# A change to a kernel

A Trainium2 kernel in Tile. Each change is traced through the code before it is run; then its result is given, and at the end why.

## The inputs

From the reference program:

~~~python
D_MODEL = 2048
BATCH = 1
SEQ = 256
DEPTH = 1
PLE_DIM = 256
MIX_WIDTH = D_MODEL
N_HEADS = 8
QK_NOPE_DIM = 128
QK_ROPE_DIM = 64
V_HEAD_DIM = 128
QK_HEAD_DIM = QK_NOPE_DIM + QK_ROPE_DIM
Q_LORA = 512
KV_LORA = 256
ATTN_WIDTH = N_HEADS * V_HEAD_DIM
ROPE_THETA = 10000.0
Q_BLOCK = 128
SSM_WIDTH = MIX_WIDTH - ATTN_WIDTH
SSM_GROUP = 16
SSM_GROUPS = SSM_WIDTH // SSM_GROUP
SSM_STATE = 64
DT_MIN = 1e-3
DT_MAX = 1e-1
N_IN = Q_LORA + KV_LORA + QK_ROPE_DIM + SSM_WIDTH
D_FF = int(math.ceil((8 * D_MODEL / 3) / 256) * 256)
EPS = 1e-6
kernel_name = "hybrid_mla_s5_parallel_heads"
_first_inputs = setup_inputs
_narrow_inputs = setup_inputs
~~~

The reference program's inputs, by name, type and shape:

~~~text
x: float32 [1, 256, 2048]
p: float32 [1, 1, 256, 256]
positions: int32 [1, 256]
g_mix_norm: float32 [1, 2048]
w_in: float32 [1, 2048, 1856]
g_q_lora: float32 [1, 512]
w_uq: float32 [1, 512, 1536]
g_kv_lora: float32 [1, 256]
w_ukv: float32 [1, 256, 2048]
g_q_head: float32 [1, 192]
g_k_head: float32 [1, 192]
lam_re: float32 [1, 64, 64]
lam_im: float32 [1, 64, 64]
log_dt: float32 [1, 64]
b_re: float32 [1, 64, 64, 16]
b_im: float32 [1, 64, 64, 16]
c_re: float32 [1, 64, 16, 64]
c_im: float32 [1, 64, 16, 64]
d_skip: float32 [1, 64, 16]
w_glu: float32 [1, 1024, 1024]
b_glu: float32 [1, 1024]
g_out_attn: float32 [1, 1024]
g_out_ssm: float32 [1, 1024]
w_o: float32 [1, 2048, 2048]
g_ffn_norm: float32 [1, 2048]
w_gate: float32 [1, 2048, 5632]
w_up: float32 [1, 2048, 5632]
w_down: float32 [1, 5632, 2048]
g_ple_norm: float32 [1, 2048]
w_ple_gate: float32 [1, 2048, 2048]
w_ple_proj: float32 [1, 256, 2048]
~~~

## The kernel

This version passes the check below. Parts that the changes do not touch are left out, as marked.

~~~python
import math
from collections import deque
from contextlib import ExitStack
import numpy as np
import concourse.bass as bass
import concourse.tile as tile
from concourse import mybir
from concourse._compat import with_exitstack
F32 = mybir.dt.float32
F32R = mybir.dt.float32r
I32 = mybir.dt.int32
AF = mybir.ActivationFunctionType
ALU = mybir.AluOpType
AX = mybir.AxisListType
D = 2048
TOK = 256
# ... lines 17 to 31 left out
C_MASK, C_MEXP, C_A8 = 0, 128, 384
N_C = 392
class Slots:
    def __init__(self, pool, tags):
        self.pool, self.free, self.own = pool, deque(tags), {}
    def try_get(self, shape, name, dtype=F32):
        if not self.free:
            return None
        tag = self.free.popleft()
        t = self.pool.tile(shape, dtype, tag=tag, name=name)
        self.own[id(t)] = (tag, t)
        return t
    def held(self):
        return [x[1].tensor.name for x in self.own.values()]
    def get(self, shape, name, dtype=F32):
        n = 0
        while True:
            t = self.try_get(shape, name, dtype)
            if t is not None:
                return t
            n += 1
            if n > 2000:
                raise RuntimeError(f"no slot for {name}: {self.held()}")
            yield None
    def get_n(self, n, shape, name, dtype=F32):
        k = 0
        while len(self.free) < n:
            k += 1
            if k > 2000:
                raise RuntimeError(f"no {n} slots for {name}: {self.held()}")
            yield None
        return [self.try_get(shape, name, dtype) for _ in range(n)]
    def put(self, *ts):
        for t in ts:
            tag, _ = self.own.pop(id(t))
            self.free.append(tag)
class Sched:
    SLACK = 2.5
    def __init__(self):
        self.tasks, self.flags = [], set()
        self.pe = self.dve = self.act = 0.0
    def add(self, gen, prio=1):
        if prio == 0:
            for v in gen:
                if v is None:
                    break
            else:
                return
        self.tasks.append([prio, gen])
        self.tasks.sort(key=lambda x: x[0])
    def room(self):
        return self.dve < self.pe + self.SLACK and self.act < self.pe + self.SLACK
    def step(self):
        self.dve = max(self.dve, self.pe - 3.0)
        self.act = max(self.act, self.pe - 3.0)
        for item in list(self.tasks):
            while item[0] == 0 or self.room():
                try:
                    v = next(item[1])
                except StopIteration:
                    self.tasks.remove(item)
                    break
                if v is None:
                    break
    def until(self, flag):
        n = 0
        while flag not in self.flags:
            self.step()
            self.pe += 1.0
            n += 1
            if n > 2000:
                raise RuntimeError(f"{flag} never comes")
class Weights:
    RAW, PART = 3, 4
# ... lines 106 to 112 stand in the diff
            ids.append(len(self.chunks))
            self.chunks.append((w, k, c0, n))
        return ids
    def load_to(self, i):
        while self.n_dma <= min(i, len(self.chunks) - 1):
            w, k, c0, n = self.chunks[self.n_dma]
            t = self.pool.tile([128, 2, n], F32, tag="raw", bufs=self.RAW, name="w_raw")
            self.nc.sync.dma_start(
                out=t, in_=w[k * 128:(k + 2) * 128, c0:c0 + n].rearrange("(k p) n -> p k n", p=128)
            )
            self.raw[self.n_dma] = t
            self.n_dma += 1
            for out, in_ in self.extra.pop(self.n_dma, ()):
                self.nc.sync.dma_start(out=out, in_=in_)
    def split_to(self, i):
        while self.n_split <= min(i, len(self.chunks) - 1):
# ... lines 129 to 134 stand in the diff
            self.nc.vector.tensor_tensor(out=lo, in0=raw, in1=hi.bitcast(F32), op=ALU.subtract)
            s = self.sched
            s.act += 2 * n * 0.83e-3 + 0.19
            s.dve = max(s.dve + 2 * n * 1.05e-3 + 0.06, s.act)
            self.part[self.n_split] = (hi, lo, s.dve)
            self.n_split += 1
    def take(self, i):
        self.split_to(i + self.PART - 1)
        self.load_to(i + self.PART - 1 + self.RAW)
        hi, lo, t = self.part.pop(i)
        self.sched.pe = max(self.sched.pe, t)
        return hi, lo
@with_exitstack
# ... lines 148 to 154 stand in the diff
    nc = tc.nc
    V, A, T = nc.vector, nc.scalar, nc.tensor
    big = ctx.enter_context(tc.tile_pool(name="big", bufs=1))
    wts = ctx.enter_context(tc.tile_pool(name="wts", bufs=1))
    con = ctx.enter_context(tc.tile_pool(name="con", bufs=1))
    sml = ctx.enter_context(tc.tile_pool(name="sml", bufs=2))
# ... lines 161 to 168 stand in the diff
    blk = {}
    blk["zq"] = W.block(w_in, 0, 16, 0, 512)
    blk["zkv"] = W.block(w_in, 0, 16, 512, 320)
    blk["uq"], blk["ukv"] = [], []
    for g in range(2):
# ... lines 174 to 187 stand in the diff
        while True:
            t = S.try_get(shape, name, dtype)
            if t is not None:
                return t
            sched.step()
            sched.pe += 1.0
            n += 1
            if n > 2000:
                raise RuntimeError(f"no slot for {name}: {S.held()}")
    def wait_n(n, shape, name, dtype=F32):
        return [wait_get(shape, name, dtype) for _ in range(n)]
    gc = con.tile([128, N_G], F32, name="gc")
    ident = con.tile([128, 128], F32, name="ident")
    id_r = con.tile([128, 128], F32R, name="id_r")
    mask_r = con.tile([128, 128], F32R, name="mask_r")
    ones = con.tile([128, 1], F32, name="ones")
    half_pi = con.tile([128, 1], F32, name="half_pi")
    gqk = con.tile([128, 1], F32, name="gqk")
    b_half = con.tile([128, 8], F32, name="b_half")
    g_os = con.tile([128, 8], F32, name="g_os")
    def stat(name, *dims):
        return con.tile([128, *dims], F32, name=name)
    rx, rx2, fq, fq2, fk, fk2 = (stat(n, 2) for n in ("rx", "rx2", "fq", "fq2", "fk", "fk2"))
    r_a, r_s, r_f, r_p = (stat(n, 2) for n in ("r_a", "r_s", "r_f", "r_p"))
    ss_z, ss_kv, ss_kr = (stat(n, 2) for n in ("ss_z", "ss_kv", "ss_kr"))
    ss_x = stat("ss_x", 2, 2)
    ss_f, ss_p = stat("ss_f", 4, 2), stat("ss_p", 4, 2)
    ss_qk = stat("ss_qk", 2, 2, NH)
    s_qk = stat("s_qk", 2, 2, NH)
    kr_s = stat("kr_s", 2, NH)
# ... lines 218 to 225 left out
        return any(a.tensor.name.startswith(("acc", "pp_")) for a in aps)
    def tt(o, a, b, op=ALU.mult):
        V.tensor_tensor(out=o, in0=a, in1=b, op=op)
        sched.dve += size(o) * 1.05e-3 + 0.1
    def ts(o, a, s1, s2=None, op0=ALU.mult, op1=ALU.add):
        V.tensor_scalar(out=o, in0=a, scalar1=s1, scalar2=s2, op0=op0, **({} if s2 is None else {"op1": op1}))
        sched.dve += size(o) * 0.55e-3 + 0.1
# ... lines 233 to 235 left out
    def act(o, i, f, **k):
        A.activation(out=o, in_=i, func=f, **k)
        sched.act += size(o) * 0.83e-3 + 0.19 + 0.09 * sum(n in k for n in ("accum_out",))
    def mm(o, a, b, start, stop):
        T.matmul(out=o, lhsT=a, rhs=b, start=start, stop=stop)
    def small(n):
        sched.pe += n
# ... lines 243 to 248 left out
        for _ in range(3):
# ... lines 250 to 252 left out
    def split(hi, lo, src, g=None):
        if g is None:
            act(hi, src, AF.Copy)
            tt(lo, src, hi.bitcast(F32), ALU.subtract)
        else:
            act(hi, src, AF.Copy, scale=g)
            stt(lo, src, g, hi.bitcast(F32), ALU.mult, ALU.subtract)
    def transpose(o, i, idt=None):
        T.transpose(out=o, in_=i, identity=ident if idt is None else idt)
        small(0.11)
    def chunk(cid, accs, lhs, first, last):
        w, k, c0, n = W.chunks[cid]
        wh, wl = W.take(cid)
        for kk in range(2):
# ... lines 267 to 273 left out
    def accs2():
        return [psa.tile([128, 512], F32, tag="acc", bufs=4, name="acc") for _ in range(2)]
    def block(ids, lhs, need=None):
        accs = accs2()
        for i, cid in enumerate(ids):
            if need is not None:
                need(W.chunks[cid][1])
            chunk(cid, accs, lhs, i == 0, i == len(ids) - 1)
        return accs
    def pp_get(name):
        return PP.get([128, 512], "pp_" + name)
    def quarter(pt, i):
        return pt[:, i * 128:i * 128 + 128]
    def splits(*items):
        for hi, lo, src, g in items:
            if g is None:
                act(hi, src, AF.Copy)
            else:
                act(hi, src, AF.Copy, scale=g)
        yield None
        for hi, lo, src, g in items:
            if g is None:
                tt(lo, src, hi.bitcast(F32), ALU.subtract)
            else:
                stt(lo, src, g, hi.bitcast(F32), ALU.mult, ALU.subtract)
    st = {}
    def s5_params():
# ... lines 301 to 345 left out
        act(cm, cm, AF.Sin, scale=-1.0, bias=half_pi)
# ... lines 347 to 380 left out
        dtab = dram.tile([2, 128, 128], F32, name="dtab")
        nc.gpsimd.dma_start(out=dtab.rearrange("r p n -> p r n"), in_=tab)
        yield None
        keep = yield from S.get([128, 3, 256], "keep")
        ta, tb, mg4 = (keep[:, i] for i in range(3))
        f4, f8 = lr[:, :32], lr[:, 32:64]
        kk = mg1
        ts(f4, rm[:, 224:256], INV_2PI)
        ts(f8, f4, 8.0, MAGIC, ALU.mult, ALU.add)
        ts(f8, f8, -MAGIC, None, ALU.add)
        stt(f8, f4, 8.0, f8, ALU.mult, ALU.subtract)
        V.tensor_copy(mg4[:, 0:32], mgm[:, 224:256])
        for f, t in ((f8, ta), (f4, tb)):
            t_ = t.rearrange("p (g a) -> p g a", a=8)
            tt(t_, f[:, :, None].to_broadcast([128, 32, 8]), a8c[:, None, :].to_broadcast([128, 32, 8]))
            ts(kk, t, MAGIC, -MAGIC, ALU.add, ALU.add)
            tt(t, t, kk, ALU.subtract)
        st["keep"] = keep
        yield 1
        bc = st["c2"]
        cr2, ci2 = (bc[:, i].rearrange("p (g h) -> p g h", h=16) for i in range(2))
        pw = [q[:, 128:256].rearrange("p (l g) -> p g l", l=4)[:, :, :, None] for q in (prr, pri)]
        et = yield from S.get([128, 1024], "et")
# ... lines 404 to 419 stand in the diff
            yield 1
            tt(f1, crb, ai)
            yield 1
            tt(f0, f0, e, ALU.subtract)
            yield 1
            tt(e, cib, ar)
            yield 1
            tt(f1, f1, e, ALU.add)
            yield 1
        st["F"] = ff
        bb = yield from S.get_n(2, [128, 32, 32], "bb")
        for b_ in bb:
            nc.gpsimd.memset(b_, 0.0)
        br2, bi2 = (st["b2"][:, i].rearrange("p (g h) -> p g h", h=16) for i in range(2))
        cb = [c[:, 128:160, None].to_broadcast([128, 32, 16]) for c in (cre, cim)]
        e0, e1 = (et[:, 512 * i:512 * i + 512].rearrange("p (g h) -> p g h", h=16) for i in range(2))
# ... lines 436 to 438 left out
        for s in range(2):
            p = slice(64 * s, 64 * s + 64)
            tt(bb[0][p, :, 16 * s:16 * s + 16], e0[p], e1[p], ALU.subtract)
# ... lines 442 to 445 left out
        for s in range(2):
            p = slice(64 * s, 64 * s + 64)
            stt(bb[1][p, :, 16 * s:16 * s + 16], e0[p], -1.0, e1[p], ALU.mult, ALU.subtract)
        yield 1
        S.put(st["b2"], bc, st["cs"], *ws)
        sched.flags.add("params")
        kp = yield from pp_get("k")
        for g in range(32):
            rho, i = g // 16, g % 16
            ih, i8 = i // 8, i % 8
# ... lines 456 to 462 stand in the diff
                yield 1
        yield None
        kv = kp.rearrange("p (i e) -> p i e", i=8)
        ks = yield from S.get([128, 8, 64], "ks")
        act(ks, kv, AF.Copy)
        yield None
        tt(ks[:, :, 0:16], ks[:, :, 0:16], ddt, ALU.add)
        PP.put(kp)
        nc.gpsimd.dma_start(out=kflat[:, :, 48:112], in_=ks)
        S.put(ks, pr, *bb)
        yield 1
        ee = []
        for ih in range(2):
            tre, tim, bre, bim, ere = yield from S.get_n(5, [128, 1024], "e")
            for i, t in enumerate((bre, bim)):
                nc.gpsimd.dma_start(out=t, in_=bE[:, i, ih * 1024:ih * 1024 + 1024])
            for i, t in enumerate((tre, tim)):
                src = bass.AP(tensor=dtab.tensor, offset=dtab.offset + i * 16384 + ih * 1024,
                              ap=[[2048, 8], [0, 16], [1, 1024]])
                nc.gpsimd.dma_start(out=t, in_=src)
# ... lines 483 to 487 left out
            tt(et, tim, bim)
# ... lines 489 to 491 left out
            tt(ere, ere, et, ALU.subtract)
# ... lines 493 to 498 left out
            ee.append((ere, tre))
        st["E"] = ee
        S.put(et)
        mt = yield from S.get_n(2, [128, 8, 2, 64], "mt")
        KS = 8 * 112
        for rho in range(2):
            for ih in range(2):
                for s in range(2):
                    off = ((ih * 2 + rho) * 2 + s) * 16 * KS
                    src = bass.AP(tensor=kpad.tensor, offset=kpad.offset + off,
                                  ap=[[16, 4], [KS, 16], [112, 8], [1, 64]])
                    nc.gpsimd.dma_start(out=mt[ih][64 * rho:64 * rho + 64, :, s, :], in_=src)
        st["M"] = mt
        yield 1
    def rot_tables():
        while "keep" not in st:
            yield None
        ta, tb, mg4 = (st["keep"][:, i] for i in range(3))
        ta, tb = (t.rearrange("p (g a) -> p g a", a=8) for t in (ta, tb))
        rot = []
        for rho in range(2):
            g = slice(16 * rho, 16 * rho + 16)
            cf, sf, dc = yield from S.get_n(3, [128, 1024], "rot")
            d3 = dc.rearrange("p (g c) -> p g c", c=64)
            act(d3, mg4[:, 16 * rho:16 * rho + 16, None].to_broadcast([128, 16, 64]), AF.Copy)
            tt(sf.rearrange("p (g a b) -> p g a b", a=8, b=8), ta[:, g, :, None].to_broadcast([128, 16, 8, 8]),
               tb[:, g, None, :].to_broadcast([128, 16, 8, 8]), ALU.add)
            yield 1
            ts(cf, sf, MAGIC, -MAGIC, ALU.add, ALU.add)
# ... lines 528 to 533 left out
            rot.append((cf, sf, dc))
        yield None
        for cf, sf, dc in rot:
            act(cf, cf, AF.Sin, scale=-SIN_SCALE, bias=half_pi)
            yield 1
            act(sf, sf, AF.Sin, scale=SIN_SCALE)
# ... lines 540 to 580 stand in the diff
            pr_ = slice(64 * rho, 64 * rho + 64)
            cf, sf, dc = rot[rho]
            wre, wim = yield from S.get_n(2, [128, 1024], "w")
            wv.append((wre, wim))
            for iq in range(4):
                pv = yield from pp_get("v")
                for i4 in range(4):
                    i = 4 * iq + i4
                    for s in range(2):
                        for r in range(2):
                            T.matmul(out=pv[64 * s:64 * s + 64, r * 256 + i4 * 64:r * 256 + i4 * 64 + 64],
                                     lhsT=ee[i // 8][r][pr_, (i % 8) * 128 + s * 64:(i % 8) * 128 + s * 64 + 64],
                                     rhs=um[s][pr_, i, :], start=True, stop=True, tile_position=(64 * rho, 64 * s))
                small(1.0)
                yield None
                h = slice(256 * iq, 256 * iq + 256)
                vr, vi = pv[:, 0:256], pv[:, 256:512]
                tt(wre[:, h], cf[:, h], vr)
                tt(tm[0][:, h], sf[:, h], vi)
                tt(wim[:, h], cf[:, h], vi)
                tt(tm[1][:, h], sf[:, h], vr)
                PP.put(pv)
                yield 1
            tt(wre, wre, tm[0], ALU.add)
            yield 1
            tt(wim, wim, tm[1], ALU.subtract)
# ... lines 607 to 629 stand in the diff
            for w in (wre, wim):
                V.tensor_tensor_scan(out=w, data0=dc, data1=w, initial=0.0, op0=ALU.mult, op1=ALU.add)
                sched.dve += 1.2
                yield 1
            sre = yield from S.get([128, 16, 64], "sre")
            sim = wre.rearrange("p (g c) -> p g c", c=64)
            V.memset(sre[:, :, 0:1], 0.0)
            wr_, wi_, c_, s_, t_ = (q.rearrange("p (g c) -> p g c", c=64)[:, :, 0:63] for q in (wre, wim, cf, sf, tm[0]))
            o0, o1 = sre[:, :, 1:64], sim[:, :, 1:64]
# ... lines 639 to 647 left out
            yield 1
            stt(o1, t_, -1.0, wi_, ALU.mult, ALU.subtract)
            V.memset(sim[:, :, 0:1], 0.0)
# ... lines 651 to 713 stand in the diff
        V.tensor_copy(pf, rt["pos"])
        for t in range(2):
            ts(ang[:, t], rt["invf"], pf[:, t:t + 1])
        ts(kq, ang, INV_2PI, MAGIC, ALU.mult, ALU.add)
        ts(kq, kq, -MAGIC, None, ALU.add)
        for c in (P1, P2, P3, P4):
            stt(ang, kq, -c, ang)
        ts(ang, ang, PI_F, -PI_F, ALU.min, ALU.max)
# ... lines 722 to 724 left out
        act(co, co, AF.Sin, scale=-1.0, bias=half_pi)
        yield None
        for i, (g, tab) in enumerate(((0, co), (1, sn), (1, co), (0, sn), (2, co), (3, sn), (3, co), (2, sn))):
            tt(rt["tab"][:, i], tab, rt["g"][:, g:g + 1, :].to_broadcast([128, 2, 32]))
        sched.flags.add("rope")
        yield 1
    def rope(o, v, base, nh):
        rt = st["rope"]
        tb = [rt["tab"][:, base + i, :, None, :].to_broadcast([128, 2, nh, 32]) for i in range(4)]
# ... lines 734 to 749 left out
    def z_task(name, n, nk, zh, zl, g0, acc, ssum, extra):
# ... lines 751 to 758 left out
        for i0 in range(0, nk, 2):
            pt = yield from pp_get("z")
# ... lines 761 to 818 left out
    def head_pair(b):
# ... lines 820 to 832 left out
        for j, x_ in enumerate((q, k)):
            pt = yield from pp_get("qk")
# ... lines 835 to 842 left out
        pt = yield from pp_get("qk")
# ... lines 844 to 855 left out
    def head(b, d, qT, kT, rT, left):
# ... lines 857 to 861 left out
        pp = yield from pp_get("at")
# ... lines 863 to 936 left out
    def norm_task(xt, cb, ss, hi, lo, g0, flag):
        for t in range(2):
            pt = yield from pp_get("n")
            act(pt, xt(t, cb), AF.Square, accum_out=ss[:, cb, t:t + 1])
            PP.put(pt)
        for i0 in range(0, 4, 2):
            pt = yield from pp_get("n")
            for i in range(2):
                for t in range(2):
                    transpose(quarter(pt, 2 * i + t), xt(t, cb)[:, (i0 + i) * 128:(i0 + i) * 128 + 128])
            yield None
            yield from splits(*((hi[cb][:, i0 + i], lo[cb][:, i0 + i], pt[:, i * 256:i * 256 + 256],
                                 gc[:, g0 + 4 * cb + i0 + i:g0 + 4 * cb + i0 + i + 1]) for i in range(2)))
            PP.put(pt)
        sched.flags.add(f"{flag}{cb}")
        yield 1
    def total_rstd(r, ss):
        v = sml.tile([128, 2], F32, tag="sv", name="sv")
# ... lines 955 to 958 left out
        ts(v, v, 1.0 / D, EPS, ALU.mult, ALU.add)
        rsqrt(r, v, 2)
    def tiles4(hi, lo, k0=0):
        def lhs(k, t):
            k -= k0
            s = slice(128 * t, 128 * t + 128)
# ... lines 965 to 968 left out
    act(b_half[:, 0:1], ones, AF.Copy)
    nc.sync.dma_start(out=gc, in_=gains)
# ... lines 971 to 973 left out
    for q in range(4):
        for h in range(2):
            nc.sync.dma_start(out=xr[q][:, 2 * h:2 * h + 2, :], in_=xT[:, 4 * q + 2 * h:4 * q + 2 * h + 2, :])
            if q == 0:
# ... lines 978 to 983 stand in the diff
    pr = wait_get([128, 896], "prm")
# ... lines 985 to 990 stand in the diff
                  "tmp": rs[:, 672:928]}
    wk_r = {n: rs[:, 672 + 64 * i:736 + 64 * i].rearrange("p (t d) -> p t d", t=2)
            for i, n in enumerate(("ang", "kq", "sn", "co"))}
    st["rope"].update(wk_r)
    st["rope"]["pos"] = rs[:, 928:930].bitcast(I32)
    st["rope"]["pf"] = rs[:, 930:932]
    nc.gpsimd.dma_start(out=st["rope"]["g"], in_=grope)
    nc.gpsimd.dma_start(out=st["rope"]["invf"], in_=ivf)
    nc.gpsimd.dma_start(out=st["rope"]["pos"], in_=pos)
    kr2 = con.tile([128, 2, 2, 64], F32, name="kr2")
    st["krraw"], st["rope"]["krr"] = kr2[:, 0], kr2[:, 1]
    xt_ = wait_n(2, [128, 2, 1024], "x_tok") if False else [wait_get([128, 1024], "x_tok") for _ in range(4)]
    b2t, c2t = wait_n(2, [128, 2, 512], "b2c2")
    st["b2"], st["c2"] = b2t, c2t
    W.extra[7] = [(c2t, c2)]
    W.extra[8] = [(b2t, b2)]
    for i in range(4):
        W.extra[9 + i] = [(xt_[i], x[128 * (i // 2):128 * (i // 2) + 128, 1024 * (i % 2):1024 * (i % 2) + 1024])]
    def h_half(q):
        for i in range(2):
            k = 2 * q + i
            a, b = k // 4, k % 4
            split(hh[a][:, b], hl[a][:, b], xr[a][:, b], gc[:, G_MIX + k:G_MIX + k + 1])
    h_half(0)
    def setup_task():
        act(id_r, ident, AF.Copy)
        act(mask_r, cs[:, C_MASK:C_MASK + 128], AF.Copy)
        tt(gqk, gc[:, G_QN:G_QN + 1], gc[:, G_KN:G_KN + 1])
        ts(b_half, gc[:, B_GLU:B_GLU + 8], 0.5)
        ts(g_os, gc[:, G_OS:G_OS + 8], 0.5)
        yield 1
    lhs_h = tiles4(hh, hl)
# ... lines 1023 to 1034 left out
    acc = block(blk["zq"], lhs_h, need_h)
    def x_stats():
# ... lines 1037 to 1045 left out
        ts(v, v, 1.0 / D, EPS, ALU.mult, ALU.add)
        rsqrt(rx, v, 2)
        tt(rx2, rx, rx)
        sched.flags.add("rx")
# ... lines 1050 to 1053 left out
    sched.add(z_task("zq", 512, 4, zqh, zql, G_QL, acc, ss_z, False), 0)
    sched.add(x_stats(), 1)
    acc = block(blk["zkv"], lhs_h)
    sched.add(z_task("zkv", 320, 2, zk[:, 0], zk[:, 1], G_KVL, acc, ss_kv, True), 0)
    sched.until("zq")
    sched.until("rx")
    sched.until("rope")
    lhs_q = lambda k, t: (zqh[:, k, 128 * t:128 * t + 128], zql[:, k, 128 * t:128 * t + 128])
    lhs_kv = lambda k, t: (zk[:, 0, k, 128 * t:128 * t + 128], zk[:, 1, k, 128 * t:128 * t + 128])
    sched.until("zkv")
    sched.add(latent_norms(), 0)
    st["o"] = ([], [])
    for g in range(2):
        for b in (2 * g, 2 * g + 1):
            qs.append(wait_get([128, 1024], "q_tok"))
            qkv_evac(b, block(blk["uq"][b], lhs_q), True)
        sched.until("fk")
        for b in (2 * g, 2 * g + 1):
            ks_.append(wait_get([128, 1024], "k_tok"))
            vs.append(wait_get([128, 2, 2, 256], "v", F32R))
            qkv_evac(b, block(blk["ukv"][b], lhs_kv), False)
        sched.add(head_norms(g), 0)
# ... lines 1076 to 1091 stand in the diff
    for t in range(2):
        for h in range(2):
            nc.gpsimd.dma_start(out=xs[t][h], in_=x[128 * t:128 * t + 128, 1024 * h:1024 * h + 1024])
    def xv(t, cb):
        return xs[t][cb // 2][:, 512 * (cb % 2):512 * (cb % 2) + 512]
    def residual(acc, r, cb):
        for t in range(2):
            stt(xv(t, cb), acc[t], r[:, t:t + 1], xv(t, cb))
    oh, ol = st["o"]
    lhs_o = tiles4(oh, ol)
    for b in range(4):
# ... lines 1103 to 1109 stand in the diff
    sl = wait_n(2, [128, 4, 256], "sl", F32R)
    def glu_out(b, acc):
        for c in range(4):
            act(sg[b][:, c], acc[c][:, 0:256], AF.Tanh, scale=0.5, bias=b_half[:, 4 * b + c:4 * b + c + 1])
        yield None
        for c in range(4):
            stt(yf[b][:, c], sg[b][:, c], 1.0, yf[b][:, c], ALU.add, ALU.mult)
        yield None
        yield from splits(*((sh[b][:, c], sl[b][:, c], yf[b][:, c], g_os[:, 4 * b + c:4 * b + c + 1])
                            for c in range(4)))
        act(sg[b], yf[b], AF.Square)
        sched.flags.add(f"s{b}")
        yield None
        if b == 1:
            S.put(*yf)
            yield None
            pp = yield from pp_get("cs")
            for t in range(2):
                for k in range(8):
                    mm(pp[:, t:t + 1], sg[k // 4][:, k % 4, 128 * t:128 * t + 128], ones, k == 0, k == 7)
            yield None
            v = sml.tile([128, 2], F32, tag="fv", name="fv")
            ts(v, pp[:, 0:2], 0.25 / 1024.0, EPS, ALU.mult, ALU.add)
            PP.put(pp)
            rsqrt(r_s, v, 2)
            S.put(*sg)
            sched.flags.add("os")
    for b in range(2):
        acc = accs2() + accs2()
# ... lines 1139 to 1144 stand in the diff
                ah, al = yh[yk[0]][:, yk[1]], yl[yk[0]][:, yk[1]]
                for c in range(4):
                    o = acc[c][:, 0:256]
                    cc = slice(128 * c, 128 * c + 128)
                    mm(o, wh[:, kk, cc], ah, i == 0 and kk == 0, False)
                    mm(o, wh[:, kk, cc], al, False, False)
                    mm(o, wl[:, kk, cc], ah, False, i == len(ids) - 1 and kk == 1)
                sched.pe += 1.3
                sched.step()
        sched.add(glu_out(b, acc), 0)
    S.put(*yh, *yl)
# ... lines 1156 to 1158 left out
    def need_s(k):
        sched.until(f"s{(k - 8) // 4}")
    for b in range(4):
        acc = block(blk["wos"][b], lhs_s, need_s)
        sched.until("os")
        residual(acc, r_s, b)
# ... lines 1165 to 1168 left out
    gh, gl = [], []
    def gate_task(b):
        h = yield from S.get([128, 4, 256], "gh", F32R)
        l = yield from S.get([128, 4, 256], "gl", F32R)
        gh.append(h)
        gl.append(l)
        f2 = lambda a: a.rearrange("p k n -> p (k n)")
        for i0 in range(0, 4, 2):
            pt = yield from pp_get("g")
            for i in range(2):
                for t in range(2):
                    transpose(quarter(pt, 2 * i + t), wsg[b % 2][:, t, (i0 + i) * 128:(i0 + i) * 128 + 128])
            yield None
            yield from splits((f2(h[:, i0:i0 + 2]), f2(l[:, i0:i0 + 2]), pt, None))
            PP.put(pt)
        sched.flags.add(f"g{b}")
    def need_f(k):
        sched.until(f"hf{(k + 1) // 4}")
    for b in range(11):
        acc = block(blk["gu"][b][0], lhs_f, need_f if b == 0 else None)
        if b == 0:
            total_rstd(r_f, ss_f)
        for t in range(2):
            act(wsg[b % 2][:, t], acc[t], AF.Silu, scale=r_f[:, t:t + 1])
        acc = block(blk["gu"][b][1], lhs_f)
        for t in range(2):
            tt(wsg[b % 2][:, t], acc[t], wsg[b % 2][:, t])
        sched.add(gate_task(b), 0)
    S.put(*fh, *fl)
    lhs_g = tiles4(gh, gl)
# ... lines 1199 to 1205 stand in the diff
        acc = block(blk["down"][b], lhs_g, need_g)
        residual(acc, r_f, b)
# ... lines 1208 to 1224 stand in the diff
    po = wait_n(2, [128, 2, 512], "po")
    for b in range(4):
        acc = block(blk["ple"][b], lhs_h2, need_p)
        if b == 0:
            total_rstd(r_p, ss_p)
# ... lines 1230 to 1243 stand in the diff
def _layout(inp):
    f = lambda n: np.asarray(inp[n])[0]
    a = {}
    xm = f("x")
    a["x"] = xm
    a["xT"] = xm.T.reshape(16, 128, TOK).transpose(1, 0, 2)
    a["pT"] = np.asarray(inp["p"])[0, 0].T.reshape(2, 128, TOK).transpose(1, 0, 2)
    a["pos"] = np.asarray(inp["positions"])[0].reshape(2, 128).T
    rows = [f(n).reshape(-1, 128) for n in ("g_mix_norm", "g_q_lora", "g_kv_lora", "g_out_attn", "g_out_ssm",
# ... lines 1253 to 1255 left out
    a["gains"] = np.concatenate(rows, 0).T
    gr = np.stack([gq[128:160], gq[160:192], gk[128:160], gk[160:192]])
    a["grope"] = np.broadcast_to(gr[None], (128, 4, 32))
    prm = []
    for n in ("lam_re", "lam_im", "log_dt"):
        v = f(n)
        if v.ndim == 1:
            v = np.broadcast_to(v[:, None], (64, 64))
        v = v.reshape(2, 2, 16, 64)
        e = np.broadcast_to(v.transpose(1, 2, 0, 3)[:, None], (2, 4, 16, 2, 64)).reshape(128, 128)
        s = v.transpose(0, 3, 1, 2).reshape(128, 1, 32)
        prm.append(np.concatenate([e, np.broadcast_to(s, (128, 4, 32)).reshape(128, 128)], 1))
    a["prm"] = np.stack(prm, 1)
    be, b2 = [], []
    for n in ("b_re", "b_im"):
        v = f(n).reshape(2, 2, 16, 64, 16)
        e = v.transpose(1, 4, 2, 0, 3)[:, None]
        be.append(np.broadcast_to(e, (2, 4, 16, 16, 2, 64)).reshape(128, 2048))
        b2.append(v.transpose(0, 3, 1, 2, 4).reshape(128, 512))
    a["bE"] = np.stack(be, 1)
    a["b2"] = np.stack(b2, 1)
    a["c2"] = np.stack([f(n).reshape(2, 2, 16, 16, 64).transpose(0, 4, 1, 2, 3).reshape(128, 512)
                        for n in ("c_re", "c_im")], 1)
    dsk = f("d_skip").reshape(2, 2, 2, 8, 16)
    dd = np.zeros((2, 2, 2, 16, 8, 16), np.float32)
    for h in range(16):
        dd[:, :, :, h, :, h] = dsk.transpose(2, 1, 0, 3, 4)[:, :, :, :, h]
    a["dd"] = dd.reshape(128, 8, 16)
    a["cst"] = _constants()
# ... lines 1285 to 1290 stand in the diff
def kernel(**inputs):
    import concourse.bacc as _bacc
    from concourse.bass_utils import run_bass_kernel_spmd as _run
    nc = _bacc.Bacc("TRN2", target_bir_lowering=False, num_devices=1)
    arrays, args = {}, []
    for name, v in _layout(inputs).items():
        v = np.ascontiguousarray(v)
        arrays[f"in_{name}_dram"] = v
        args.append(nc.dram_tensor(f"in_{name}_dram", v.shape, mybir.dt.from_np(v.dtype), kind="ExternalInput").ap())
    args.append(nc.dram_tensor("out_0_dram", (TOK, D), F32, kind="ExternalOutput").ap())
# ... lines 1301 to 1303 left out
    return r.results[0]["out_0_dram"].reshape(1, TOK, D)
~~~

## The check

Each version is built for the chip and then run in the instruction-level simulator with its race detector on. The run must end, and the outputs must be finite and agree with the reference within bounds. A version can fail by a data race, a semaphore race, a deadlock, NaN or inf, wrong values, a read of memory that it has not written, or a refusal by the build. The simulator fills memory that was never written with NaN and refuses most reads of bytes that still belong to an earlier tile. Tile gives a tile its slot at its first write; tiles of one tag take their slots in the order in which the code first writes them, while other ready work may be reordered; a deadlock over slots is found when the kernel is built. The race detector takes semaphore waits and drains, with what follows from them, as order. Queue order serves between TensorE's matmuls and transposes, except in the row-tile case below; on another engine it does not order a compute instruction's write after an earlier compute instruction's read, whatever the distance. It also counts as data races, when nothing orders them, two engines on one PSUM bank and 32-partition quadrant, reads included; two matmuls from different row tiles of one tiling mode into one bank and quadrant; and two Pool instructions in which different Q7 cores both read or both write the same 16 partitions, the cores being counted from each operand's start partition. A wait on an engine's compute instruction covers its earlier compute instructions. Most reads of SBUF or PSUM bytes last written under another tensor's name are refused, padding included.

## Change 1, to the kernel above

~~~diff
--- before.py
+++ after.py
@@ -106,7 +106,7 @@
     def __init__(self, nc, pool, sched):
         self.nc, self.pool, self.sched, self.chunks = nc, pool, sched, []
         self.raw, self.part, self.n_dma, self.n_split = {}, {}, 0, 0
-        self.extra = {}
+        self.extra, self.native = {}, set()
     def block(self, w, k0, nk, c0, n):
         ids = []
         for k in range(k0, k0 + nk, 2):
@@ -129,6 +129,10 @@
             self.load_to(self.n_split)
             n = self.chunks[self.n_split][3]
             raw = self.raw.pop(self.n_split)
+            if self.n_split in self.native:
+                self.part[self.n_split] = (raw, None, 0.0)
+                self.n_split += 1
+                continue
             hi = self.pool.tile([128, 2, n], F32R, tag="w_hi", bufs=self.PART, name="w_hi")
             lo = self.pool.tile([128, 2, n], F32R, tag="w_lo", bufs=self.PART, name="w_lo")
             self.nc.scalar.activation(out=hi, in_=raw, func=AF.Copy)
@@ -148,7 +152,7 @@
 def hybrid_layer_kernel(
     ctx: ExitStack,
     tc: tile.TileContext,
-    x, xT, pT, pos, gains, grope, prm, bE, b2, c2, dd, cst, eye, ivf,
+    x, xT, pT, pos, gains, grope, prm, bE, b2, c2, dd, cst, eye, ivf, sel,
     w_in, w_uq, w_ukv, w_glu, w_o, w_gate, w_up, w_down, w_ple_gate, w_ple_proj,
     out,
 ):
@@ -161,8 +165,7 @@
     psa = ctx.enter_context(tc.tile_pool(name="psa", bufs=1, space=bass.MemoryType.PSUM))
     psb = ctx.enter_context(tc.tile_pool(name="psb", bufs=1, space=bass.MemoryType.PSUM))
     dram = ctx.enter_context(tc.tile_pool(name="scratch", bufs=1, space=bass.MemoryType.DRAM))
-    S = Slots(big, [f"s{i}" for i in range(34)])
-    SF = Slots(big, [f"f{i}" for i in range(4)])
+    S = Slots(big, [f"s{i}" for i in range(39)])
     PP = Slots(psb, [f"pp{i}" for i in range(4)])
     sched = Sched()
     W = Weights(nc, wts, sched)
@@ -174,14 +177,15 @@
         blk["uq"] += [W.block(w_uq, 0, 4, 384 * b, 384) for b in (2 * g, 2 * g + 1)]
         blk["ukv"] += [W.block(w_ukv, 0, 2, 512 * b, 512) for b in (2 * g, 2 * g + 1)]
     blk["u"] = [W.block(w_in, 0, 16, 832 + 512 * b, 512) for b in range(2)]
+    blk["pp"] = [W.block(w_ple_proj, 0, 2, 512 * b, 512) for b in range(4)]
+    W.native.update(i for b in blk["pp"] for i in b)
     blk["woa"] = [W.block(w_o, 0, 8, 512 * b, 512) for b in range(4)]
-    blk["glu"] = [W.block(w_glu, 0, 8, 512 * b, 512) for b in range(2)]
+    blk["glu"] = [[W.block(w_glu, k, 2, 512 * b, 512)[0] for k in (0, 4, 2, 6)] for b in range(2)]
     blk["wos"] = [W.block(w_o, 8, 8, 512 * b, 512) for b in range(4)]
     blk["gu"] = []
     for b in range(11):
         blk["gu"].append((W.block(w_gate, 0, 16, 512 * b, 512), W.block(w_up, 0, 16, 512 * b, 512)))
     blk["down"] = [W.block(w_down, 0, 44, 512 * b, 512) for b in range(4)]
-    blk["pp"] = [W.block(w_ple_proj, 0, 2, 512 * b, 512) for b in range(4)]
     blk["ple"] = [W.block(w_ple_gate, 0, 16, 512 * b, 512) for b in range(4)]
     def wait_get(shape, name, dtype=F32):
         n = 0
@@ -404,16 +408,16 @@
         ff = []
         for rho in range(2):
             g = slice(16 * rho, 16 * rho + 16)
-            fre = yield from SF.get([128, 16, 80], "fre")
-            fim = yield from SF.get([128, 16, 80], "fim")
+            fre = yield from S.get([128, 16, 64], "fre")
+            fim = yield from S.get([128, 16, 64], "fim")
             ff.append((fre, fim))
             act(fre[:, :, 0:16], cr2[:, g], AF.Copy)
             act(fim[:, :, 0:16], ci2[:, g], AF.Copy)
-            shp = [128, 16, 4, 16]
+            shp = [128, 16, 3, 16]
             crb, cib = (c[:, g, None, :].to_broadcast(shp) for c in (cr2, ci2))
-            ar, ai = (q[:, g].to_broadcast(shp) for q in pw)
-            f0, f1 = (f[:, :, 16:80].rearrange("p g (l h) -> p g l h", l=4) for f in (fre, fim))
-            e = et.rearrange("p (g l h) -> p g l h", g=16, l=4)
+            ar, ai = (q[:, g, 0:3].to_broadcast(shp) for q in pw)
+            f0, f1 = (f[:, :, 16:64].rearrange("p g (l h) -> p g l h", l=3) for f in (fre, fim))
+            e = et[:, 0:768].rearrange("p (g l h) -> p g l h", g=16, l=3)
             tt(f0, crb, ar)
             yield 1
             tt(e, cib, ai)
@@ -456,7 +460,7 @@
             q = ih * 2 + rho
             o = kp[32 * q:32 * q + 32, i8 * 64:i8 * 64 + 64]
             for r in range(2):
-                T.matmul(out=o, lhsT=bb[r][:, g], rhs=ff[rho][r][:, i, 0:64], start=(r == 0), stop=(r == 1),
+                T.matmul(out=o, lhsT=bb[r][:, g], rhs=ff[rho][r][:, i, :], start=(r == 0), stop=(r == 1),
                          tile_position=(0, 32 * q))
             small(0.12)
             if g % 8 == 7:
@@ -540,41 +544,37 @@
             yield 1
         S.put(st["keep"])
         st["rot"] = rot
-    def s5_main(ut):
-        um = yield from S.get_n(2, [128, 16, 64], "um")
-        for s in range(2):
-            uq2 = []
-            for r in range(2):
-                uc = yield from S.get([64, 4, 256], "uc")
-                c0 = s * 512 + r * 256
-                for t in range(2):
-                    for j in range(4):
-                        nc.gpsimd.dma_start(out=uc[32 * t:32 * t + 32, 3 - j, :], in_=ut[t][j::4, c0:c0 + 256])
-                uq2.append(uc)
-            ud = yield from S.get_n(2, [64, 8, 2, 64], "ud")
-            yield None
-            yield None
-            for r in range(2):
-                for ih in range(2):
-                    o = ud[ih][:, :, r].rearrange("c i (j h) -> c i j h", j=4)
-                    i_ = uq2[r][:, :, 128 * ih:128 * ih + 128].rearrange("c j (i h) -> c i j h", h=16)
-                    act(o, i_, AF.Copy)
-                yield 1
-            S.put(*uq2)
-            for ih in range(2):
-                pt = yield from pp_get("u")
+    def u_task(s, acc):
+        if s == 0:
+            for t in range(2):
+                ts(rxm[:, t], st["mk"], rx[:, t:t + 1])
+        while "um" not in st:
+            st["um"] = yield from S.get_n(2, [128, 16, 64], "um")
+        um = st["um"]
+        for ih in range(2):
+            pt = yield from pp_get("u")
+            for t in range(2):
+                v = yield from S.get([128, 8, 2, 4, 16], "uv")
+                i_ = acc[t].rearrange("p (r q i h) -> p q r i h", r=2, q=2, h=16)[:, ih]
+                for j in range(4):
+                    act(v[:, :, :, 3 - j, :].rearrange("p i r h -> p r i h"), i_, AF.Copy, scale=rxm[:, t, j:j + 1])
+                yield None
                 for i in range(8):
-                    transpose(pt[:, i * 64:i * 64 + 64], ud[ih][:, i].rearrange("c r e -> c (r e)"), ident[:64, :64])
-                yield None
-                act(um[s][:, 8 * ih:8 * ih + 8].rearrange("p i c -> p (i c)"), pt, AF.Copy)
-                PP.put(pt)
-            S.put(*ud)
-            yield 1
-        S.put(*ut)
+                    mm(pt[:, i * 64 + 32 * t:i * 64 + 32 * t + 32], v[:, i].rearrange("p r j h -> p (r j h)"),
+                       st["sel"], True, True)
+                small(0.6)
+                S.put(v)
+            yield None
+            act(um[s][:, 8 * ih:8 * ih + 8].rearrange("p i c -> p (i c)"), pt, AF.Copy)
+            PP.put(pt)
+        sched.flags.add(f"um{s}")
+    def s5_main():
+        while "um1" not in sched.flags:
+            yield None
+        um = st["um"]
         while "rot" not in st or "M" not in st:
             yield None
         mt, ee, ff, rot = st["M"], st["E"], st["F"], st["rot"]
-        sv, yms = [], []
         wv = []
         tm = yield from S.get_n(2, [128, 1024], "tm")
         for rho in range(2):
@@ -607,23 +607,7 @@
             yield 1
         for e in ee:
             S.put(*e)
-        for rho in range(2):
-            pr_ = slice(64 * rho, 64 * rho + 64)
-            ym = yield from S.get([128, 16, 64], "ym")
-            yms.append(ym)
-            for ih in range(2):
-                pm = yield from pp_get("m")
-                for i8 in range(8):
-                    for s in range(2):
-                        T.matmul(out=pm[64 * s:64 * s + 64, i8 * 64:i8 * 64 + 64], lhsT=um[s][pr_, 8 * ih + i8, :],
-                                 rhs=mt[ih][pr_, i8, s, :], start=True, stop=True, tile_position=(64 * rho, 64 * s))
-                small(1.0)
-                yield None
-                act(ym[:, 8 * ih:8 * ih + 8].rearrange("p i e -> p (i e)"), pm, AF.Copy)
-                PP.put(pm)
-                yield 1
-        S.put(*um, *mt)
-        yt = []
+        y3 = [[], [], []]
         for rho in range(2):
             cf, sf, dc = rot[rho]
             wre, wim = wv[rho]
@@ -651,63 +635,46 @@
             yield 1
             S.put(wim, cf, sf, dc)
             fre, fim = ff[rho]
-            ym = yms[rho]
+            if rho == 0:
+                for lst, n, d in zip(y3, ("yf", "yh", "yl"), (F32, F32R, F32R)):
+                    lst += yield from S.get_n(2, [128, 4, 256], n, d)
+            pr_ = slice(64 * rho, 64 * rho + 64)
             for ih in range(2):
                 pf = yield from pp_get("y")
                 for i8 in range(8):
                     i = 8 * ih + i8
                     for s in range(2):
                         p = slice(64 * s, 64 * s + 64)
+                        o = pf[p, i8 * 64:i8 * 64 + 64]
+                        T.matmul(out=o, lhsT=um[s][pr_, i, :], rhs=mt[ih][pr_, i8, s, :], start=True, stop=False,
+                                 tile_position=(64 * rho, 64 * s))
                         for r, (a, f) in enumerate(((sre, fre), (sim, fim))):
-                            T.matmul(out=pf[p, i8 * 64:i8 * 64 + 64], lhsT=a[p, i, :], rhs=f[p, i, 16:80],
-                                     start=(r == 0), stop=(r == 1), tile_position=(64 * s, 64 * s))
-                small(2.0)
+                            T.matmul(out=o, lhsT=a[p, i, :], rhs=f[p, i, :], start=False, stop=(r == 1),
+                                     tile_position=(64 * s, 64 * s))
+                small(3.0)
                 yield None
-                yv = ym[:, 8 * ih:8 * ih + 8].rearrange("p i e -> p (i e)")
-                tt(yv, pf, yv, ALU.add)
+                yg = yield from S.get([128, 4, 128], "yg")
+                act(yg.rearrange("p l (i h) -> p i l h", h=16), pf.rearrange("p (i l h) -> p i l h", i=8, l=4),
+                    AF.Gelu_apprx_tanh)
                 PP.put(pf)
-            S.put(sre, wre)
-            SF.put(fre, fim)
-            yg = yield from S.get([128, 4, 16, 16], "yg")
-            yield None
-            act(yg.rearrange("p l g h -> p g l h"), ym.rearrange("p g (l h) -> p g l h", l=4), AF.Gelu_apprx_tanh)
-            S.put(ym)
-            if not yt:
-                yt += yield from S.get_n(2, [128, 1024], "yt")
-            for s in range(2):
-                for t in range(2):
-                    p0 = 64 * s + 32 * t
-                    c0 = s * 512 + rho * 256
-                    nc.gpsimd.dma_start(out=yt[t][:, c0:c0 + 256],
-                                        in_=yg.rearrange("p l g h -> p l (g h)")[p0:p0 + 32])
-            S.put(yg)
-            yield 1
-        S.put(*tm)
-        while SF.free:
-            S.free.append(SF.free.popleft())
-        yield None
-        yield None
-        y3 = [[], [], []]
-        for q in range(2):
-            yf = yield from S.get([128, 4, 256], "yf")
-            yh = yield from S.get([128, 4, 256], "yh", F32R)
-            yl = yield from S.get([128, 4, 256], "yl", F32R)
-            for kh in range(2):
+                yield None
                 pt = yield from pp_get("yt")
-                for k in range(2):
-                    for t in range(2):
-                        c0 = (4 * q + 2 * kh + k) * 128
-                        transpose(quarter(pt, 2 * k + t), yt[t][:, c0:c0 + 128])
+                for l in range(4):
+                    transpose(quarter(pt, l), yg[:, l])
                 yield None
-                act(yf[:, 2 * kh:2 * kh + 2].rearrange("p k n -> p (k n)"), pt, AF.Copy)
+                k = 2 * rho + ih
+                for s in range(2):
+                    act(y3[0][s][:, k].rearrange("p (c l) -> p c l", l=4),
+                        pt.rearrange("p (l s c) -> p s c l", l=4, s=2)[:, s], AF.Copy)
                 PP.put(pt)
-            yield from splits((yh, yl, yf, None))
-            for a, b in zip(y3, (yf, yh, yl)):
-                a.append(b)
-            yield 1
-        S.put(*yt)
-        st["y"] = y3
-        sched.flags.add("y")
+                S.put(yg)
+            S.put(sre, wre, fre, fim)
+            k = slice(2 * rho, 2 * rho + 2)
+            yield from splits(*((y3[1][s][:, k], y3[2][s][:, k], y3[0][s][:, k], None) for s in range(2)))
+            st["y"] = y3
+            sched.flags.add(f"y{rho}")
+            yield 1
+        S.put(*tm, *um, *mt)
     def rope_prep():
         rt = st["rope"]
         pf, ang, kq, sn, co = rt["pf"], rt["ang"], rt["kq"], rt["sn"], rt["co"]
@@ -978,6 +945,10 @@
                 W.load_to(h)
         W.load_to(min(q + 1, 3))
     nc.gpsimd.dma_start(out=ident, in_=eye)
+    rxm = stat("rxm", 2, 4)
+    ms = con.tile([128, 36], F32, name="ms")
+    nc.gpsimd.dma_start(out=ms, in_=sel)
+    st["sel"], st["mk"] = ms[:, 0:32], ms[:, 32:36]
     cs = wait_get([128, N_C], "cs")
     st["cs"] = cs
     nc.gpsimd.dma_start(out=cs, in_=cst)
@@ -985,6 +956,8 @@
     st["prm"] = pr
     nc.gpsimd.dma_start(out=pr[:, 0:768], in_=prm.rearrange("p a b -> p (a b)"))
     nc.gpsimd.dma_start(out=pr[:, 768:896], in_=dd.rearrange("p a b -> p (a b)"))
+    pr32 = wait_get([128, 2, 256], "pr32")
+    nc.gpsimd.dma_start(out=pr32, in_=pT)
     rs = wait_get([128, 1024], "rope")
     st["rope"] = {"tab": rs[:, 0:512].rearrange("p (i t d) -> p i t d", i=8, t=2),
                   "g": rs[:, 512:640].rearrange("p (g d) -> p g d", g=4), "invf": rs[:, 640:672],
@@ -1076,16 +1049,27 @@
         for b in (2 * g, 2 * g + 1):
             sched.add(head_pair(b), 1)
     S.put(zqh, zql, zk)
-    ut = None
     for b in range(2):
-        acc = block(blk["u"][b], lhs_h)
-        if b == 0:
-            ut = wait_n(2, [128, 1024], "ut")
-        for t in range(2):
-            act(ut[t][:, 512 * b:512 * b + 512], acc[t], AF.Copy, scale=rx[:, t:t + 1])
+        sched.add(u_task(b, block(blk["u"][b], lhs_h)), 0)
     S.put(*hh, *hl)
     sched.add(rot_tables(), 2)
-    sched.add(s5_main(ut), 1)
+    sched.add(s5_main(), 1)
+    pjd = dram.tile([4, 2, 128, 512], F32, name="pjd")
+    for b in range(4):
+        acc = accs2()
+        w, k, c0, n = W.chunks[blk["pp"][b][0]]
+        raw = W.take(blk["pp"][b][0])[0]
+        for kk in range(2):
+            for t in range(2):
+                mm(acc[t], pr32[:, kk, 128 * t:128 * t + 128], raw[:, kk], kk == 0, kk == 1)
+            sched.pe += 1.75
+            sched.step()
+        pj = wait_get([128, 2, 512], "pj")
+        for t in range(2):
+            act(pj[:, t], acc[t], AF.Copy)
+            nc.gpsimd.dma_start(out=pjd[b, t], in_=pj[:, t])
+        S.put(pj)
+    S.put(pr32)
     sched.until("oa")
     S.put(rs)
     xs = [wait_n(2, [128, 1024], "xs") for _ in range(2)]
@@ -1103,7 +1087,7 @@
         acc = block(blk["woa"][b], lhs_o)
         residual(acc, r_a, b)
     S.put(*oh, *ol)
-    sched.until("y")
+    sched.until("y0")
     yf, yh, yl = st["y"]
     sg = wait_n(2, [128, 4, 256], "sg")
     sh = wait_n(2, [128, 4, 256], "sh", F32R)
@@ -1139,6 +1123,8 @@
         ids = blk["glu"][b]
         for i, cid in enumerate(ids):
             w, k, c0, n = W.chunks[cid]
+            if i == 2:
+                sched.until("y1")
             wh, wl = W.take(cid)
             for kk in range(2):
                 yk = (k + kk) // 4, (k + kk) % 4
@@ -1199,7 +1185,6 @@
     def need_g(k):
         sched.until(f"g{k // 4}")
     ph, pl = [], []
-    pr32 = None
     for b in range(4):
         ph.append(wait_get([128, 4, 256], "ph", F32R))
         pl.append(wait_get([128, 4, 256], "pl", F32R))
@@ -1208,17 +1193,10 @@
         sched.add(norm_task(xv, b, ss_p, ph, pl, G_PLE, "hp"), 0)
         if b == 0:
             S.put(*wsg)
-            pr32 = wait_get([128, 2, 256], "pr32")
-            nc.gpsimd.dma_start(out=pr32, in_=pT)
-    pq = wait_get([128, 2, 2, 256], "pq", F32R)
-    split(pq[:, 0], pq[:, 1], pr32)
-    S.put(*gh, *gl, pr32)
-    pj = [wait_n(4, [128, 512], "pj") for _ in range(2)]
-    lhs_p = lambda k, t: (pq[:, 0, k, 128 * t:128 * t + 128], pq[:, 1, k, 128 * t:128 * t + 128])
-    for b in range(4):
-        acc = block(blk["pp"][b], lhs_p)
-        for t in range(2):
-            act(pj[t][b], acc[t], AF.Copy)
+            pj = wait_n(4, [128, 2, 512], "pj")
+            for c in range(4):
+                nc.gpsimd.dma_start(out=pj[c], in_=pjd[c].rearrange("t p n -> p t n"))
+    S.put(*gh, *gl)
     lhs_h2 = tiles4(ph, pl)
     def need_p(k):
         sched.until(f"hp{(k + 1) // 4}")
@@ -1230,14 +1208,14 @@
         for t in range(2):
             o = po[b % 2][:, t]
             act(o, acc[t], AF.Sigmoid, scale=r_p[:, t:t + 1])
-            tt(o, o, pj[t][b])
+            tt(o, o, pj[b][:, t])
             tt(o, o, xv(t, b), ALU.add)
             nc.sync.dma_start(out=out[128 * t:128 * t + 128, 512 * b:512 * b + 512], in_=o)
 def _constants():
     c = np.zeros((128, N_C), np.float32)
     q = np.arange(128)
     c[:, C_MASK:C_MASK + 128] = np.where(q[None, :] <= q[:, None], 0.0, -1e30)
-    c[:, C_MEXP:C_MEXP + 128] = ((q // 16) % 4)[:, None]
+    c[:, C_MEXP:C_MEXP + 128] = ((q // 16) % 4 + 1)[:, None]
     c[:, C_MEXP + 128:C_MEXP + 256] = np.repeat(np.arange(1, 5), 32)[None, :]
     c[:, C_A8:C_A8 + 8] = np.arange(8)[None, :]
     return c
@@ -1285,6 +1263,8 @@
     a["eye"] = np.eye(128, dtype=np.float32)
     inv = 1.0 / (np.float32(10000.0) ** (np.arange(0, 64, 2, dtype=np.float32) / np.float32(64.0)))
     a["ivf"] = np.broadcast_to(inv.astype(np.float32)[None], (128, 32))
+    q = np.arange(128)
+    a["sel"] = np.concatenate([q[:, None] // 4 == np.arange(32), q[:, None] % 4 == np.arange(4)], 1).astype(np.float32)
     for n in ("w_in", "w_uq", "w_ukv", "w_glu", "w_o", "w_gate", "w_up", "w_down", "w_ple_gate", "w_ple_proj"):
         a[n] = f(n)
     return a
~~~

### Trace

1. Inventory, in diff order.
- `Weights`: a `native` set. `split_to` passes `raw` through unsplit as `(raw, None, 0.0)` (tag "raw", 3 buffers).
- Signature: a new `sel` input.
- Pools: `SF` (4 tags) goes, and `S` grows from 34 to 39 tags.
- Block order: `pp` moves up after `u` and becomes native. `glu` is taken in the order k = 0, 4, 2, 6.
- F tables: `[128,16,80]` becomes `[128,16,64]`, with 3 computed lags instead of 4. The K matmul now reads `i, :`.
- `u_task` replaces the DMA reshape with masked copies and a selection matmul into `pt`. It writes `um`.
- `s5_main`: `pm`, `ym` and `yt` go. Three matmuls per output accumulate in `pf`, followed by gelu, transposes and copies into `y3`. Flags are `y0` and `y1`.
- New `rxm`, `ms`, an early `pr32`, and the DRAM tile `pjd`.
- Main flow: pp blocks follow the u blocks, and `pj` is reloaded near the end.
- `C_MEXP` gains 1 and `sel` is built on the host.

2. Native chunks. Call the pp chunks P to P+3. `take(P-1)` runs `split_to(P+2)` and `load_to(P+5)`. Loads P+3 to P+5 need the slots of raw P to P+2, whose readers are matmuls traced later. Is that a cycle? Matmul P needs only raw P, `pr32` and an accumulator. Load P+3 waits for matmul P, and matmul P+3 waits for load P+3, so the chain runs forward. Both operands are F32, K=128, M=128 and N=512, one full bank. `wl` being `None` is harmless, because the pp loop reads only `[0]`.

3. Slots and space. Removed: 4 × 16·80·4 = 20,480 bytes per partition. Added: 5 × 4096 = 20,480 if an S slot is 4096 bytes, as the `[128, 1024]` F32 tiles suggest. `ms` (144 bytes) and `rxm` (32 bytes) are small, and the full total cannot be formed. The new F tiles are 16·64·4 = 4096 bytes and fit.

4. F and E algebra. Old F columns 16:80 held powers 1 to 4 for the state term. New F columns 0:64 hold powers 0 to 3: the copy of C at 0:16, then `q[:, g, 0:3]`. `et[:, 0:768]` = 16·3·16, which matches `shp`. The missing power must come from E: `((q // 16) % 4 + 1)` adds one to every E exponent, so `C λ^l (λ s)` equals the old `C λ^(l+1) s`. The K product used 0:64 before, so it is unchanged. The lines that build the table from `C_MEXP` are left out, but the shift is consistent with what is printed.

5. `u_task`. Before the loop `rxm[:, t]` is mask times `rx`. `rx` was awaited by `sched.until("rx")`, and `ms` is loaded by DMA before it. `acc[t].rearrange("p (r q i h) -> p q r i h")` gives 2·2·8·16 = 512. `v` slice `3 - j` holds the tokens with p%4 = j. For i=0, t=0 the matmul takes lhsT `[128, 128]` and rhs `sel` `[128, 32]` into columns 0:32. For i=7, t=1 it takes columns 480:512. Each output names one token 4c+j, with partition r·64 + (3-j)·16 + h, which is the old layout. All 128 rows of `v` are written: four slices of j, each a full copy. The `start=True` on every matmul clears bits only, and nothing accumulates in this bank.

6. Are the accumulators of the second u block reused too early? Tag "acc" has 4 buffers, and u0, u1, pp0 and pp1 each take two, in that order. After `add`, `u_task(1)` has done ih=0, t=0. The two steps in pp0 take it to the `yield None` after t=1's matmuls. The pp1 matmul is therefore traced before the ih=1 reads of u1. Its slot may need those reads. They need a `uv` slot from the front of the free deque and nothing from pp1, so other ready work can be scheduled around it. No cycle appears in the printed lines.

7. The new accumulation in `pf`. The quoted lines are:
`o = pf[p, i8 * 64:i8 * 64 + 64]`,
`T.matmul(out=o, lhsT=um[s][pr_, i, :], ... start=True, stop=False, tile_position=(64 * rho, 64 * s))`,
then `T.matmul(out=o, lhsT=a[p, i, :], ... start=False, ... tile_position=(64 * s, 64 * s))` twice.
- rho=0, i8=0, s=0: row tile 0, then rows 0 and 0, column tile 0. Same row tile.
- rho=0, i8=0, s=1: the first matmul is at (0, 64), the next two at (64, 64). All three write partitions 64:128, columns 0:64, of one bank.
- rho=0, i8=3, s=1: again (0, 64), then (64, 64).
- rho=1, i8=0, s=0: (64, 0), then (0, 0), into partitions 0:64.
- rho=1, i8=7, s=1: (64, 64) throughout, clean.
So in each rho, one value of s mixes row tiles 0 and 64 in one bank and the same quadrants.

8. Does anything order those pairs? Between them stand no other-engine instruction, wait or drain. They are consecutive `T.matmul` calls, and `small(3.0)` only changes a modelled number. The Trainium skill's PSUM page says different row tiles cannot access one bank at the same time, that software must synchronise them, and that this raises the collision error or gives silently wrong sums. Program order on TensorE is not accepted by the check across row tiles of one tiling mode in one bank and quadrant. Tile gives two TensorE instructions only queue order, which does not suffice here. The removed code avoided the mix: `pm` used row tile 64·rho throughout, and old `pf` used (64·s, 64·s), where different rows met different quadrants. `pv` has one row tile per rho, and `kp` uses row 0 only.

9. Could the tiling modes differ, so that the rule misses them? K is 64 for all: `um[s][pr_, ...]` is 64 partitions, and `a[p, ...]` is 64. M is 64 for all. It is one 64×64 mode, so the rule applies.

10. Remaining places. Gelu from `pf` into `yg` uses matching `p i l h` views (8·4·16). Transposes fill four quarters of `pt`. `pt` as `(l s c)` goes to `(c l)`, token 4c+l, and k = 2·rho+ih matches channel s·512+rho·256+ih·128. GLU chunks k=0 and 4 read only indices 0,1 of both `yh` tiles, written before `y0`; k=2 and 6 follow `sched.until("y1")`. `pjd[b, t]` is written before `pjd[c]` is read, as one tracked DRAM tile. All views, as the instructions take them, have at most four dimensions. No build refusal is visible.

11. Weighing. Values, space and slots appear sound, though a build-time slot cycle cannot be wholly excluded with so many lines left out. The `pf` groups certainly put two row tiles of one mode into one bank and quadrant with nothing between. The forecast is a data race on the first such pair, rho=0, i8=0, s=1.

Verdict before the run: it fails with a data race (chance of passing: 8 in 100).

### Result

The version failed with a data race.

~~~text
PsumBankConflict: PSUM bank conflict (core 0): PE WRITE(pp_y_2628) and the earlier PE WRITE(pp_y_2628) both use PSUM bank 7, partitions 64-95, and nothing orders them: the earlier instruction is PE instruction #1225 and engine PE is only synchronized with PE instructions through #1182. PSUM collision: two Tensor Engine matmuls from different row tiles (stationary operands at SBUF partitions 0 and 64, tiling mode 64x64) write the same PSUM bank quadrant (partitions 64-127 and 64-127) without ordering. The PE array runs different row tiles of one tiling mode concurrently; on trn2 this is NRT error 1004 (PSUM_COLLISION) at 4 or more fp32 columns per matmul and silently wrong sums at 1-2 columns.
Prior Instruction I-2632 :  PE Matmult wait:S[DMASW6_49]>=64 out=[dt.float32@pp_y_2628_set+32768:[[512, 64], [1, 64]]] in=[dt.float32@mt_2141_set+64:[[1024, 64], [1, 64]], dt.float32@um_1235_set:[[1024, 64], [1, 64]]] start_tensor_calc=True stop_tensor_calc=False tile_size=(64, 64) tile_position=(0, 64) 
Current Instruction I-2633 :  PE Matmult out=[dt.float32@pp_y_2628_set+32768:[[512, 64], [1, 64]]] in=[dt.float32@fre_820_set+65536:[[1024, 64], [1, 64]], dt.float32@sre_2501_set+65536:[[1024, 64], [1, 64]]] start_tensor_calc=False stop_tensor_calc=False tile_size=(64, 64) tile_position=(64, 64) 
~~~

## Trying a fix

Steps 7 and 8 found it. In the message, I-2632 reads `um` at `tile_position=(0, 64)` and I-2633 reads `sre`/`fre` at (64, 64). Both write `pp_y_2628`, bank 7; PE is synchronized only through #1182, before #1225. Each row tile needs its own bank, summed outside PSUM.

~~~diff
--- before.py
+++ after.py
@@ -641,4 +641,15 @@
             pr_ = slice(64 * rho, 64 * rho + 64)
             for ih in range(2):
+                yg = yield from S.get([128, 4, 128], "yg")
+                yv = yg.rearrange("p l (i h) -> p i l h", h=16)
+                pm = yield from pp_get("m")
+                for i8 in range(8):
+                    for s in range(2):
+                        T.matmul(out=pm[64 * s:64 * s + 64, i8 * 64:i8 * 64 + 64], lhsT=um[s][pr_, 8 * ih + i8, :],
+                                 rhs=mt[ih][pr_, i8, s, :], start=True, stop=True, tile_position=(64 * rho, 64 * s))
+                small(1.0)
+                yield None
+                act(yv, pm.rearrange("p (i l h) -> p i l h", i=8, l=4), AF.Copy)
+                PP.put(pm)
                 pf = yield from pp_get("y")
                 for i8 in range(8):
@@ -647,15 +658,12 @@
                         p = slice(64 * s, 64 * s + 64)
                         o = pf[p, i8 * 64:i8 * 64 + 64]
-                        T.matmul(out=o, lhsT=um[s][pr_, i, :], rhs=mt[ih][pr_, i8, s, :], start=True, stop=False,
-                                 tile_position=(64 * rho, 64 * s))
                         for r, (a, f) in enumerate(((sre, fre), (sim, fim))):
-                            T.matmul(out=o, lhsT=a[p, i, :], rhs=f[p, i, :], start=False, stop=(r == 1),
+                            T.matmul(out=o, lhsT=a[p, i, :], rhs=f[p, i, :], start=(r == 0), stop=(r == 1),
                                      tile_position=(64 * s, 64 * s))
-                small(3.0)
+                small(2.0)
                 yield None
-                yg = yield from S.get([128, 4, 128], "yg")
-                act(yg.rearrange("p l (i h) -> p i l h", h=16), pf.rearrange("p (i l h) -> p i l h", i=8, l=4),
-                    AF.Gelu_apprx_tanh)
+                tt(yv, pf.rearrange("p (i l h) -> p i l h", i=8, l=4), yv, ALU.add)
                 PP.put(pf)
+                act(yg, yg, AF.Gelu_apprx_tanh)
                 yield None
                 pt = yield from pp_get("yt")
~~~

`pm` now sees only row tile 64·rho. In `pf`, rows 0 and 64 meet different quadrants. The add takes one PSUM operand, and `yg` is taken before the banks, one slot at a time as before. The new risks are a shifted slot order, since more yields separate the steps, and a second fault in the GLU or `pjd` stretch that the race hid. The first is small and the second moderate, so a pass is likely. Chance of passing: 80 in 100.

The patched version passed the check.

The run confirms the cure in the check; no chip ran it. `pm` takes one row tile for each rho, and `pf` no longer mixes row tiles in a quadrant. "Each row tile needs its own bank" is too strong: `pf` still takes rows 0 and 64 in one bank, in different quadrants, and a semaphore wait between two such matmuls would order them within one quadrant too. Given up is the three-product accumulation: a `pm` bank, a copy and an add return. No other printed place mixes row tiles so.

## Why change 1 failed

The deciding rule stands in the check and the Trainium skill's PSUM page: queue order does not serve between row tiles of one tiling mode in one bank and quadrant. Before the change the two products went to separate tiles, joined by `tt(yv, pf, yv, ALU.add)`.

A run on a chip would meet this fault as well: these writes are 64 columns wide, and the skill gives error 1004 from 4 fp32 columns up.

The trace in hindsight. The forecast of a data race was right, and by the real cause. Step 7 decided it; steps 8 and 9 excluded an ordering and a differing tiling mode. Step 4's view that `C_MEXP` plus one restores the dropped power rested on left-out lines. The patched version keeps that shift, the 39 slots, the early native blocks, `pjd` and the GLU order 0, 4, 2, 6, so the doubts on values, slots and a build-time cycle in steps 2, 3, 4, 6 and 11 are settled for the check.

To carry over. When several matmuls write one PSUM bank, in one accumulation group or in several, write out the `tile_position` of each for every loop value. Check that any two that reach one quadrant from different row tiles of one tiling mode are ordered by more than the queue.
